# A change to a kernel

A Trainium2 kernel in raw Bass. Each change is traced through the code before it is run; then its result is given, and at the end why.

## The inputs

From the reference program:

~~~python
D_MODEL = 2048
BATCH = 1
SEQ = 256
DEPTH = 1
CHUNK = 64
Q_BLOCK = 128
SB_HEADS = 8
SB_HEAD_DIM = 128
D_SB = SB_HEADS * SB_HEAD_DIM
D_CONV = D_MODEL // 2
CONV_WIDTH = 31
D_FF = 4 * D_MODEL
EPS = 1e-6
IN_SPLITS = (D_SB, D_SB, D_SB, D_CONV, D_CONV, D_MODEL, D_MODEL)
D_IN = sum(IN_SPLITS)
MEM_LEN = 256
RMS_EPS = 1e-6
DN_HEAD_DIM = 128
DN_WIDTH = D_MODEL // 2
DN_HEADS = DN_WIDTH // DN_HEAD_DIM
DN_CONV = 4
DN_CHUNK = 64
RW_HEAD_DIM = 64
RW_WIDTH = D_MODEL - DN_WIDTH
RW_HEADS = RW_WIDTH // RW_HEAD_DIM
RW_DECAY_LORA = 64
RW_AAA_LORA = 64
RW_GATE_LORA = 128
RW_GN_EPS = 64e-5
DN_COLS = 4 * DN_WIDTH + 2 * DN_HEADS
RW_COLS = 3 * RW_WIDTH + RW_DECAY_LORA + RW_AAA_LORA + RW_GATE_LORA
IN_COLS = DN_COLS + RW_COLS
XA_HEADS = 4
XA_HEAD_DIM = 128
XA_WIDTH = XA_HEADS * XA_HEAD_DIM
FFN_HIDDEN = 4 * D_MODEL
_drawn_inputs = setup_inputs
def setup_inputs(seed=0):
    out = dict(first_inputs(seed))
    for name, value in second_inputs(seed + 1).items():
        if name != "x":
            out[name + "_2"] = value
    return out
def setup_inputs(seed=0):
    import zlib
    import numpy as np
    out = dict(_drawn_inputs(seed))
    spreads = {}
    factors = {'g_conv_ln': 3.865,
     'b_conv_ln': 4.654,
     'g_post_mix': 3.362,
     'g_pre_mlp': 3.772,
     'g_post_mlp': 4.06,
     'mix_norm_w_2': 4.854,
     'dn_norm_w_2': 64.0,
     'rw_w2_2': 64.0,
     'rw_a0_2': 5.393,
     'rw_a2_2': 5.964,
     'rw_k_k_2': 64.0,
     'rw_k_a_2': 8.0,
     'rw_ln_w_2': 175.908,
     'rw_ln_b_2': 200.0,
     'xa_norm_w_2': 42.911,
     'mem_norm_w_2': 43.053,
     'ffn_norm_w_2': 35.328,
     'final_norm_w_2': 21.082}
    for name, (base, spread) in spreads.items():
        noise = np.random.default_rng([zlib.crc32(name.encode()), seed]).standard_normal(out[name].shape)
        drawn = base * np.exp(spread * noise) if base else spread * noise
        out[name] = jnp.asarray(drawn.astype(out[name].dtype))
    for name, factor in factors.items():
        out[name] = (out[name] * factor).astype(out[name].dtype)
    return out
~~~

## The kernel

This version passes the check below. Parts that the changes do not touch are left out, as marked.

~~~python
from contextlib import ExitStack
import numpy as np
import concourse.bass as bass
from concourse import mybir
F32 = mybir.dt.float32
F32R = mybir.dt.float32r
ALU = mybir.AluOpType
ACT = mybir.ActivationFunctionType
AX = mybir.AxisListType
P = 128
T = 256
D = 2048
DT = D // P
EPS = 1e-6
PAD = 4
COLS = T + PAD
BW = 256
KG = 4
RING = 4
# ... lines 20 to 47 left out
    before = (i[:, None] < i[None, :]).astype(np.float32)
# ... lines 49 to 62 left out
class Gemm:
    def __init__(self, plan, name, w, k, n0, n, x, kind, dst, x_from=0, bias=None, k0=0, apart=P, norm=None):
        self.name, self.w, self.n0, self.x, self.kind, self.dst = name, w, n0, x, kind, dst
        self.k0, self.x_from, self.bias, self.apart, self.norm = k0, x_from, bias, apart, norm
        self.groups = k // (P * KG)
        self.blocks = n // BW
        self.b0, self.s0, self.sum0, self.sq0 = plan.blocks, plan.slabs, plan.sums, plan.squares
        self.unroll = 4 if self.groups == 1 else 2
        self.turn = self.unroll * self.groups
        plan.blocks += self.blocks
        plan.slabs += self.blocks * self.groups
        plan.sums += self.blocks if kind != "store" else 0
        plan.squares += self.blocks if kind == "relu2" else 0
        plan.stages.append(self)
        assert self.s0 % RING == 0 and self.turn % RING == 0
    def slab(self, i, block, j):
        o = block * self.groups + j
        return o % RING, self.s0 // RING + i * (self.turn // RING) + o // RING, self.s0 + i * self.turn + o
class Steps:
    def __init__(self, sem, names):
        self.sem, self.names, self.n = sem, names, 0
    def at(self, name, r=0):
        return r * len(self.names) + self.names.index(name) + 1
    def done(self, ins, name, r=0):
        self.n += 1
        assert self.at(name, r) == self.n, (name, r, self.names[(self.n - 1) % len(self.names)])
        ins.then_inc(self.sem, 1)
    def wait(self, eng, name, r=0):
        eng.wait_ge(self.sem, self.at(name, r))
class Plan:
    def __init__(self):
        self.blocks = self.slabs = self.sums = self.squares = 0
        self.stages = []
def build_program(nc, a, out):
    plan = Plan()
    ctx = ExitStack()
    with ctx:
# ... lines 100 to 107 left out
        def sem(name):
            return ctx.enter_context(nc.semaphore(name))
# ... lines 110 to 113 left out
        sq = at("sq", [P, 2, T], F32)
        rs = at("rs", [P, T], F32)
        sq_sum = at("sq_sum", [P, T], F32)
        resid = at("resid", [P, DT, T], F32)
        xa_at = top[0]
        xa = at("xa", [P, DT, 2 * T], F32R)
        xb_at = top[0]
        xb = at("xb", [P, DT, 2 * T], F32R)
        work_at = top[0]
        work = at("work", [P, 64, COLS], F32)
# ... lines 124 to 139 left out
        g_glu = Gemm(plan, "glu", w_in, D, 3072, 2048, xb, "normed", (work, TA, PAD), norm=0)
        g_qkv = Gemm(plan, "qkv", w_in, D, 0, 3072, xa, "store", (work, TQ, PAD), bias=V1["b_in"])
        g_gsb = Gemm(plan, "gate_sb", w_in, D, 5120, 2048, xa, "store", (work, TGS, PAD), bias=V1["b_in"] + 40)
        g_gcv = Gemm(plan, "gate_cv", w_in, D, 7168, 2048, xa, "store", (work, TGC, PAD), bias=V1["b_in"] + 56)
        g_sbo = Gemm(plan, "sb_out", a["w_sb_out"], D // 2, 0, D, xb, "mult", (work, TGS, PAD))
# ... lines 145 to 156 stand in the diff
        raw_in = [sem(f"raw_in{n}") for n in range(RING)]
        hi_ready = sem("hi_ready")
        lo_ready = sem("lo_ready")
        slab_used = sem("slab_used")
        half_out = sem("half_out")
        evacuated = sem("evacuated")
        summed = sem("summed")
        squared, rounded, scaled = sem("squared"), sem("rounded"), sem("scaled")
        x_ready = sem("x_ready")
        norm_sq, norm_used, norm_sum = sem("norm_sq"), sem("norm_used"), sem("norm_sum")
        norm_rs, norm_nx, norm_hi = sem("norm_rs"), sem("norm_nx"), sem("norm_hi")
        y_weighted, y_ready, added_dve, added_pool, folded = [sem(n) for n in ("y_weighted", "y_ready", "added_dve", "added_pool",
                                                                                "folded")]
        dve_seq, act_seq = sem("dve_seq"), sem("act_seq")
        glu_sig, glu_u = sem("glu_sig"), sem("glu_u")
        att_z, att_zs, att_ln, att_sp, att_s, att_t = [sem("att_" + n) for n in ("z", "zs", "ln", "sp", "s", "t")]
        att_a, att_vt, att_o, att_hi, att_lo, att_vp = [sem("att_" + n) for n in ("a", "vt", "o", "hi", "lo", "vp")]
        conv_done, merged_hi, merged = sem("conv_done"), sem("merged_hi"), sem("merged")
        gate_sb, gate_cv = sem("gate_sb"), sem("gate_cv")
        ln_sum, ln_mid, ln_sq, ln_var, ln_std = [sem("ln_" + n) for n in ("sum", "mid", "sq", "var", "std")]
        ln_y, ln_sig, ln_f, ln_hi = [sem("ln_" + n) for n in ("y", "sig", "f", "hi")]
        out_ready, out_done = sem("out_ready"), sem("out_done")
        masks_in, mem_in = sem("masks_in"), sem("mem_in")
        mem_sq, mem_sum, mem_rs, mem_hi, kv_out, kv_in = [sem(n) for n in ("mem_sq", "mem_sum", "mem_rs", "mem_hi",
                                                                           "kv_out", "kv_in")]
        MEM, MEM_SQ, MEM_SUM, MEM_RS, ADD_TMP = 32, 48, 50, 51, 52
        seq = {"dve": 0, "act": 0}
        def dve_link(ins):
            seq["dve"] += 1
            ins.then_inc(dve_seq, 1)
# ... lines 187 to 191 left out
        def run_blocks(eng, n, unroll, body, after=None, each=None):
            whole = n // unroll
            if after is None and each is None and whole > 1:
# ... lines 195 to 206 left out
        def load_weights(sp, g, part=0):
            w = g.w.rearrange("(k p) n -> p k n", p=P)
            def one(v, j):
# ... lines 210 to 212 left out
                sp.dma_start(raw[:, slot], w[:, k:k + KG, g.n0 + v * BW:g.n0 + (v + 1) * BW]).then_inc(raw_in[slot], 16)
# ... lines 214 to 220 left out
            def block(i, v):
                first = sp.snap(g.n0 + (i * g.unroll + v) * BW) if not isinstance(i, int) else g.n0 + (i * g.unroll + v) * BW
                for j in range(g.groups):
# ... lines 224 to 226 left out
                    sp.dma_start(raw[:, slot], w[:, k:k + KG, bass.ds(first, BW)]).then_inc(raw_in[slot], 16)
            run_blocks(sp, g.blocks, g.unroll, block)
        def split_hi_one(act, g, j):
            slot, turn, s = g.slab(0, 0, j)
            act.wait_ge(raw_in[slot], turn * 16 + 16)
            act.wait_ge(slab_used, s + 1)
            nc.scalar.activation(hi[:, slot], raw[:, slot], ACT.Copy).then_inc(hi_ready, 1)
        def split_lo_one(dve, g, j):
            slot, turn, s = g.slab(0, 0, j)
            dve.wait_ge(hi_ready, s + 1)
            nc.vector.tensor_tensor(lo[:, slot], raw[:, slot], hi[:, slot].bitcast(F32), ALU.subtract).then_inc(lo_ready, 1)
        def split_hi(act, g, i, v, each=None, left=0):
            for j in range(g.groups - left):
                slot, turn, s = g.slab(i, v, j)
                act.wait_ge(raw_in[slot], turn * 16 + 16)
                act.wait_ge(slab_used, s + 1)
                nc.scalar.activation(hi[:, slot], raw[:, slot], ACT.Copy).then_inc(hi_ready, 1)
                if each:
                    each()
        def take_half(act, g, i, v):
            b = g.b0 + i * g.unroll + v
            par = (g.b0 + v) % 2
            act.wait_ge(slab_used, g.slab(i, v, g.groups - 1)[2] + 1 + RING)
            act.wait_ge(evacuated, b + 2)
            if g.bias is None:
                nc.scalar.activation(half[:, :, :], pg[:, par, :, T:2 * T], ACT.Copy).then_inc(half_out, 1)
            else:
                for t in range(2):
                    c = g.bias + 2 * (i * g.unroll + v) + t
                    ins = nc.scalar.activation(half[:, t], pg[:, par, t, T:2 * T], ACT.Identity,
                                               bias=vec[:, bass.ds(c, 1)])
                ins.then_inc(half_out, 1)
        def gemm_act(act, g, after=None, follows=None, each=None, left=0, after_first=False):
            def block(i, v):
                split_hi(act, g, i, v + 1, each)
                take_half(act, g, i, v)
            run_blocks(act, g.blocks - 1, g.unroll, block, after, each)
            if follows:
                split_hi(act, follows, 0, 0, each, left)
            n = g.blocks - 1
            if after_first:
                after(n)
            take_half(act, g, n // g.unroll, n % g.unroll)
            if after and not after_first:
                after(n)
        def split_lo(dve, g, i, v, each=None, left=0):
# ... lines 273 to 279 left out
        def evacuate(dve, g, i, v):
            t = i * g.unroll + v
            par = (g.b0 + v) % 2
            into, tile, off = g.dst
            dve.wait_ge(half_out, g.b0 + t + 1)
            psum = pg[:, par, :, 0:T]
            place = into[:, bass.ds(tile + 2 * t, 2), off:off + T]
            if g.kind == "store":
                nc.vector.tensor_tensor(place, psum, half[:, :, :], ALU.add).then_inc(evacuated, 1)
                return
            own = g.sum0 + t + 1
            if g.kind in ("add", "mult"):
                nc.vector.tensor_tensor(half[:, :, :], psum, half[:, :, :], ALU.add).then_inc(summed, 1)
                dve.wait_ge(summed, own)
                nc.vector.tensor_tensor(place, place, half[:, :, :],
                                        ALU.add if g.kind == "add" else ALU.mult).then_inc(evacuated, 1)
                return
            if g.kind == "scaled":
                nc.vector.tensor_tensor(half[:, :, :], psum, half[:, :, :], ALU.add).then_inc(summed, 1)
                dve.wait_ge(summed, own)
                dve.wait_ge(mem_rs, 1)
                nc.vector.tensor_tensor(place, half[:, :, :], work[:, MEM_RS, None, PAD:COLS].to_broadcast([P, 2, T]),
                                        ALU.mult).then_inc(evacuated, 1)
                return
            if g.kind == "normed":
                nc.vector.tensor_tensor(half[:, :, :], psum, half[:, :, :], ALU.add).then_inc(summed, 1)
                dve.wait_ge(summed, own)
                norm_rs_dve(dve, g.norm)
                nc.vector.tensor_tensor(place, half[:, :, :], rs[:, None, :].to_broadcast([P, 2, T]),
                                        ALU.mult).then_inc(evacuated, 1)
                return
            own_sq = g.sq0 + t + 1
            nc.vector.tensor_tensor(sq[:, :, :], psum, half[:, :, :], ALU.add).then_inc(summed, 1)
            dve.wait_ge(summed, own)
            norm_rs_dve(dve, g.norm)
            nc.vector.scalar_tensor_tensor(out=sq[:, :, :], in0=sq[:, :, :], scalar=0.0,
                                           in1=rs[:, None, :].to_broadcast([P, 2, T]), op0=ALU.max,
                                           op1=ALU.mult).then_inc(scaled, 1)
            dve.wait_ge(scaled, own_sq)
            nc.vector.tensor_tensor(sq[:, :, :], sq[:, :, :], sq[:, :, :], ALU.mult).then_inc(squared, 1)
            dve.wait_ge(squared, own_sq)
            nc.vector.tensor_copy(place, sq[:, :, :]).then_inc(rounded, 1)
            dve.wait_ge(rounded, own_sq)
            rest = into[:, bass.ds(tile + 2 * t, 2), T:2 * T]
            nc.vector.tensor_tensor(rest, sq[:, :, :], place.bitcast(F32), ALU.subtract).then_inc(evacuated, 1)
        def gemm_dve(dve, g, after=None, follows=None, each=None, left=0):
            def block(i, v):
                split_lo(dve, g, i, v + 1, each)
                evacuate(dve, g, i, v)
            run_blocks(dve, g.blocks - 1, g.unroll, block, after, each)
            if follows:
                split_lo(dve, follows, 0, 0, each, left)
            n = g.blocks - 1
            evacuate(dve, g, n // g.unroll, n % g.unroll)
            if after:
                after(n)
        def gemm_pe(pe, g, after=None, x_tiles=None, of=None, each=None, begun=0):
            def block(i, v, waits=False):
                par = (g.b0 + v) % 2
                k0 = begun if begun and not i and not v else 0
                pe.wait_ge(evacuated, g.b0 + i * g.unroll + v + 1)
                for j in range(g.groups):
                    slot, turn, s = g.slab(i, v, j)
                    pe.wait_ge(hi_ready, s + 1)
                    if waits and of:
                        pe.wait_ge(evacuated, of.b0 + KG // 2 * (j + 1) + 2)
                    elif waits:
                        pe.wait_ge(x_ready, x_tiles + KG * (j + 1))
                    for t in range(2):
                        c = t * g.apart
                        for k in range(k0, KG):
                            kk = g.x_from + j * KG + k
                            nc.tensor.matmul(pg[:, par, t, :], lhsT=hi[:, slot, k, c:c + P], rhs=g.x[:, kk, :],
                                             start=(j == 0 and k == 0), stop=False)
                    pe.wait_ge(lo_ready, s + 1 + RING)
                    for t in range(2):
                        c = t * g.apart
                        for k in range(k0, KG):
                            kk = g.x_from + j * KG + k
                            ins = nc.tensor.matmul(pg[:, par, t, 0:T], lhsT=lo[:, slot, k, c:c + P],
                                                   rhs=g.x[:, kk, 0:T], start=False,
                                                   stop=(j == g.groups - 1 and k == KG - 1))
                    ins.then_inc(slab_used, 1)
# ... lines 363 to 373 stand in the diff
                run_blocks(pe, g.blocks, g.unroll, block, after, each)
        FIRST_SQ = 24
        first_square = lambda k: work[:, FIRST_SQ + k, PAD:COLS]
        def first_act(act, j):
            act.wait_ge(resid_in[j], 16)
            for k in range(4 * j, 4 * j + 4):
                nc.scalar.activation(xb[:, k, 0:T], resid[:, k], ACT.Copy, scale=v1("g_pre_mix", k)).then_inc(first_hi, 1)
                if not k % 4:
                    split_hi_one(act, g_glu, j)
                if not k % 2:
                    nc.scalar.activation(first_square(k), resid[:, k], ACT.Square).then_inc(norm_sq, 2)
        def first_pool(pool):
            total = sq_sum[:, :]
            for k in range(DT):
# ... lines 388 to 391 left out
                else:
                    pool.wait_ge(norm_sq, k + 2)
                if k:
                    pool.wait_ge(norm_used, k)
# ... lines 396 to 398 left out
                ins.then_inc(norm_used, 1)
# ... lines 400 to 407 left out
        def square_tile(act, n, k, src, off, tile0):
            if n or k >= 2:
                act.wait_ge(norm_used, DT * n + k - 1)
            nc.scalar.activation(sq[:, k % 2], src[:, tile0 + k, off:off + T], ACT.Square).then_inc(norm_sq, 1)
# ... lines 412 to 417 left out
        def norm_root(act, n):
            if n in POOLED:
                act.wait_ge(norm_sum, POOLED.index(n) + 1)
            else:
                act.wait_ge(norm_used, DT * (n + 1))
            act_link(nc.scalar.activation(rs[:, :], ps[0][:, 0:T], ACT.Ln, scale=1.0 / D, bias=EPS))
            nc.scalar.activation(rs[:, :], rs[:, :], ACT.Exp, scale=-0.5).then_inc(norm_rs, 1)
# ... lines 425 to 432 left out
        def mem_pool(pool, k):
            if not k:
                pool.wait_ge(mem_in, 16)
# ... lines 436 to 438 left out
            nc.gpsimd.tensor_tensor(square, work[:, MEM + k, PAD:COLS], work[:, MEM + k, PAD:COLS], ALU.mult).then_inc(mem_sq, 1)
            pool.wait_ge(mem_sq, k + 1)
            total = work[:, MEM_SUM, PAD:COLS]
            if k:
                pool.wait_ge(mem_sum, k)
                ins = nc.gpsimd.tensor_tensor(total, total, square, ALU.add)
# ... lines 445 to 461 stand in the diff
            act_link(nc.scalar.activation(rs_mem, ps[1][:, 0:T], ACT.Ln, scale=1.0 / D, bias=EPS))
            nc.scalar.activation(rs_mem, rs_mem, ACT.Exp, scale=-0.5).then_inc(mem_rs, 1)
        def mem_total(pe):
# ... lines 465 to 472 stand in the diff
                if k:
                    pool.wait_ge(norm_used, DT * n + k)
                    ins = nc.gpsimd.tensor_tensor(sq_sum[:, :], sq_sum[:, :], sq[:, k % 2], ALU.add)
                else:
                    if POOLED.index(n):
# ... lines 478 to 483 stand in the diff
        def norm_split_act(act, m, x, tmp=half, k0=0, k1=DT):
            for k in range(k0, k1):
                act.wait_ge(norm_nx, DT * m + k + 1)
                nc.scalar.activation(x[:, k, 0:T], tmp[:, k % 2], ACT.Copy).then_inc(norm_hi, 1)
        def gained_act(act, n, m, gain, k):
            nc.scalar.activation(xa[:, k, 0:T], resid[:, k], ACT.Copy, scale=gain(k)).then_inc(norm_hi, 1)
# ... lines 490 to 508 left out
        def total_later(pe, n, slabs):
            yield from skip(slabs)
            norm_total(pe, n)
            yield
# ... lines 513 to 524 left out
        def norm_pe(pe, n, k0=0, k1=DT):
            for k in range(k0, k1):
                pe.wait_ge(norm_sq, DT * n + k + 1)
                ins = nc.tensor.matmul(ps[0][:, 0:T], lhsT=const("ones"), rhs=sq[:, k % 2],
                                       start=(k == 0), stop=(k == DT - 1))
                ins.then_inc(norm_used, 1)
        def norm_rs_dve(dve, n):
            dve.wait_ge(norm_rs, n + 1)
        def norm_split_dve(dve, m, x, src, off, tile0, gain, x_tiles, tmp=half, k0=0, k1=DT):
            for k in range(k0, k1 + 1):
                if k < k1:
                    if k >= 2:
                        dve.wait_ge(x_ready, x_tiles + k - 1)
# ... lines 538 to 550 left out
        def y_weight_act(act, k, weight):
            y = work[:, YS + k, PAD:COLS]
            nc.scalar.activation(y, y, ACT.Copy, scale=weight(k)).then_inc(y_weighted, 1)
        def y_beside_act(act, g, e, n, weight):
            def after(m):
                if m:
                    act.wait_ge(evacuated, g.b0 + m + 2)
                    for k in (2 * m - 2, 2 * m - 1):
                        y_act(act, e, n, k, weight)
# ... lines 560 to 574 stand in the diff
            nc.vector.tensor_tensor(y4(q), y4(q), rs[:, None, :].to_broadcast([P, 4, T]), ALU.mult).then_inc(y_ready, 1)
        def y_add_dve(dve, e, q):
            dve.wait_ge(y_ready, 4 * e + q + 1)
            nc.vector.tensor_tensor(resid4(q), resid4(q), y4(q), ALU.add).then_inc(added_dve, 1)
        def y_add_pool(pool, e, q):
            pool.wait_ge(y_ready, 4 * e + q + 1)
            nc.gpsimd.tensor_tensor(resid4(q), resid4(q), y4(q), ALU.add).then_inc(added_pool, 1)
# ... lines 582 to 586 left out
        def next_act(act, e, n, q, weight):
            wait_added(act, e, q)
            for k in range(4 * q, 4 * q + 4):
                nc.scalar.activation(xa[:, k, 0:T], resid[:, k], ACT.Copy, scale=weight(k)).then_inc(norm_hi, 1)
            nc.scalar.activation(y4(q), resid4(q), ACT.Square).then_inc(norm_sq, 4)
        def next_dve(dve, m, q, weight):
            for k in range(4 * q, 4 * q + 4):
                gained_dve(dve, m, weight, k)
        def fold(dve, e, n):
            add = nc.vector.tensor_tensor
# ... lines 597 to 599 left out
            for i, (o, x, y) in enumerate(steps):
                if i < 3:
                    dve.wait_ge(norm_sq, DT * n + 4 * i + 8)
                if i:
                    dve.wait_ge(folded, 4 * e + i)
                add(o, x, y, ALU.add).then_inc(folded, 1)
            dve.wait_ge(folded, 4 * e + 4)
            add(sq_sum[:, :], work[:, YS, PAD:COLS], work[:, YS + 1, PAD:COLS], ALU.add).then_inc(norm_used, DT)
# ... lines 608 to 611 left out
        post_mlp_w, mix_w = lambda k: v1("g_post_mlp", k), lambda k: v2("mix_norm_w_2", k)
# ... lines 613 to 661 left out
        def att_act(act, m):
            h = m // 2
            if m % 2 == 0 and h > 0:
                act.wait_ge(att_o, h)
                nc.scalar.activation(xb[:, h - 1, 0:T], ps[3][:, 0:T], ACT.Copy).then_inc(att_hi, 1)
            if h >= SB_H:
                return
            if m % 2 == 0:
# ... lines 670 to 672 left out
                nc.scalar.activation(vt[:, :, :], ps[2][:, 0:T].rearrange("p (a b) -> p a b", a=2),
                                     ACT.Copy).then_inc(att_vt, 1)
# ... lines 675 to 681 left out
        def att_dve(dve, m):
# ... lines 683 to 697 left out
                nc.vector.tensor_tensor(diag(la), diag(la), both("before"), ALU.mult).then_inc(att_sp, 1)
            else:
                dve.wait_ge(att_s, h + 1)
                dve_link(nc.vector.tensor_tensor(zs[:, :], zs[:, :], ps[1][:, 0:3 * P], ALU.subtract))
                nc.vector.tensor_tensor(diag(zs), diag(zs), both("before_big"), ALU.add).then_inc(att_t, 1)
# ... lines 703 to 720 left out
        def ln_act(act, m):
# ... lines 722 to 734 left out
            if m == 5:
                act.wait_ge(ln_f, 1)
                nc.scalar.activation(xb[:, 8:16, 0:T], conv_y, ACT.Copy).then_inc(ln_hi, 1)
        def ln_mid_dve(dve):
            dve.wait_ge(ln_sum, 1)
            nc.vector.scalar_tensor_tensor(out=conv_y, in0=ps[0][:, None, 0:T].to_broadcast([P, 8, T]),
                                           scalar=-1.0 / CV, in1=conv_y, op0=ALU.mult, op1=ALU.add).then_inc(ln_mid, 1)
# ... lines 742 to 762 left out
        def merge_act(act, m):
            if m >= 0:
                act.wait_ge(merged, m + 1)
                nc.scalar.activation(pair(xa, m), pair(gates(TGS), m), ACT.Copy).then_inc(merged_hi, 1)
        def merge_dve(dve, m):
            if m >= 1:
                dve.wait_ge(merged_hi, m)
                nc.vector.tensor_tensor(pair(xa, m - 1, T, 2 * T), pair(gates(TGS), m - 1),
                                        pair(xa, m - 1).bitcast(F32), ALU.subtract).then_inc(x_ready, 2)
            if m < 8:
                dve.wait_ge(evacuated, g_cvo.b0 + m + 3)
                nc.vector.tensor_tensor(pair(gates(TGS), m), pair(gates(TGS), m), pair(gates(TGC), m),
                                        ALU.add).then_inc(merged, 1)
        def blocks_out(eng, g):
            eng.wait_ge(evacuated, g.b0 + g.blocks + 2)
        def v2(name, i=0):
            c = NV1 + V2[name] + i
            return vec[:, c:c + 1]
        w2in = a["w_in_2"]
        DQ, DK, DV, DZ, RR, RK, RV, RL, RG, GA, GB = 0, 8, 16, 24, 32, 40, 48, 56, 57, 58, 59
        g_dn = Gemm(plan, "dn", w2in, D, 0, 1024, xa, "normed", (work, DQ, PAD), norm=4)
# ... lines 784 to 791 left out
        g_xq = Gemm(plan, "xa_q", a["xa_wq_2"], D, 0, 512, xa, "normed", (work, 8, PAD), norm=5)
        g_xo = Gemm(plan, "xa_o", a["xa_wo_2"], 512, 0, D, xb, "add", (resid, 0, 0))
        ff2 = []
# ... lines 795 to 941 left out
        class Trio:
            def __init__(self, name, pe, dve, act, pool=None):
                self.pool = Steps(sem(f"{name}_pool"), pool) if pool else None
                self.pe, self.dve, self.act = (Steps(sem(f"{name}_{e}"), x) for e, x in
# ... lines 946 to 948 left out
        dn_acc, dn_sig, dn_silu = sem("dn_acc"), sem("dn_sig"), sem("dn_silu")
        z_sig, z_done = sem("z_sig"), sem("z_done")
# ... lines 951 to 1027 left out
        def l2_scale(dve, b):
            L2.act.wait(dve, "root", b)
# ... lines 1030 to 1035 left out
        def gates_act(act):
            blocks_out(act, g_gab)
            act.wait_ge(masks_in, 32)
# ... lines 1039 to 1052 left out
        def gates_dve(dve):
            blocks_out(dve, g_gab)
            dve.wait_ge(masks_in, 32)
# ... lines 1056 to 1249 left out
        def dnf_pe(pe):
            yield
            DF.act.wait(pe, "sq")
# ... lines 1253 to 1263 left out
        def dnf_dve(dve):
            yield from skip(3)
            DF.act.wait(dve, "root")
# ... lines 1267 to 1285 left out
        def step_of(gen):
            return lambda: next(gen, None)
# ... lines 1288 to 1295 left out
        lora_in, zeroed = sem("lora_in"), sem("zeroed")
        l_shifted, k_shifted, r_shifted, v_shifted = [sem(n + "_shifted") for n in "lkrv"]
# ... lines 1298 to 1323 left out
        def rwp_pe(pe):
# ... lines 1325 to 1338 left out
            RP.act.wait(pe, "sq")
# ... lines 1340 to 1407 left out
        def rwp_dve(dve):
# ... lines 1409 to 1429 left out
            RP.act.wait(dve, "root")
# ... lines 1431 to 1458 left out
        MATS = [("ba", rw_a, rw_kk), ("ka", work[:, RK:RK + 8, PAD:COLS], rw_kk), ("br", rw_a, work[:, RR:RR + 8, PAD:COLS]),
# ... lines 1460 to 1462 left out
        RW.first = Steps(sem("rw_first"), ["m0a", "m0b"])
# ... lines 1464 to 1474 left out
        def mat(pe, i, r):
            name, left, right = MATS[i]
# ... lines 1477 to 1714 left out
        def rwn_pe(pe):
# ... lines 1716 to 1718 left out
            RN.act.wait(pe, "sq")
# ... lines 1720 to 1740 left out
        def rwn_dve(dve):
# ... lines 1742 to 1746 left out
            RN.act.wait(dve, "root")
# ... lines 1748 to 1769 left out
        def scores_pe(pe, q):
            pe.wait_ge(evacuated, g_xq.b0 + q + 1 + 2)
# ... lines 1772 to 1796 left out
        def xat_beside_pe(pe, n):
            yield
            yield
            norm_total(pe, n)
            yield
            yield
            yield
            pe.wait_ge(kv_in, 16)
            scores_pe(pe, 0)
            yield
            values_pe(pe)
            yield
        def begin_xo_pe(pe):
# ... lines 1810 to 1817 left out
            pe.wait_ge(lo_ready, s + 1 + RING)
# ... lines 1819 to 1904 left out
        def _(pool):
# ... lines 1906 to 1908 left out
            pool.dma_start(masks[:, :, :], a["masks"]).then_inc(masks_in, 16)
            pool.dma_start(al, a["dn_ab"]).then_inc(masks_in, 16)
            pool.dma_start(work[:, MEM:MEM + DT, PAD:COLS], a["mem"]).then_inc(mem_in, 16)
            def mem_pairs(k):
                if k < DT // 2:
                    mem_pool(pool, 2 * k)
                    mem_pool(pool, 2 * k + 1)
            norm_pool(pool, 1, mem_pairs)
# ... lines 1917 to 1924 stand in the diff
                pool.dma_start(rw_lw[h][64:P, :], a["rw_a2_2"][:, 512 * h:512 * h + 512]).then_inc(lora_in, 16)
            for r in range(4):
# ... lines 1927 to 1933 stand in the diff
            norm_pool(pool, 7)
        @block.scalar
        def _(act):
            act.wait_ge(gain_in, 16)
            for j in range(4):
                first_act(act, j)
            def first_norm():
                yield
                norm_root(act, 0)
# ... lines 1943 to 1960 left out
            blocks_out(act, g_gcv)
# ... lines 1962 to 1966 left out
                gate_act(act, TGC, m, gate_cv)
            gemm_act(act, g_sbo, beside_sbo, follows=g_cvo)
            gemm_act(act, g_cvo, lambda m: merge_act(act, m - 1), follows=g_wo)
            merge_act(act, 7)
# ... lines 1971 to 1979 stand in the diff
                yield
                yield
                norm_root(act, 1)
                mem_root_act(act)
# ... lines 1984 to 1986 left out
                next_act(act, 0, 2, 0, pre_mlp_w)
                yield
                yield
                next_act(act, 0, 2, 1, pre_mlp_w)
                yield
                next_act(act, 0, 2, 2, pre_mlp_w)
                yield
                yield
                next_act(act, 0, 2, 3, pre_mlp_w)
                yield
            norms = post_mix()
            gemm_act(act, g_mk, follows=g_mv, each=step_of(norms))
# ... lines 1999 to 2011 stand in the diff
                yield
            gemm_act(act, g_dn, lambda m: conv_act(act, m - 1) if m else None, follows=g_gab, each=step_of(mix_root()))
            gemm_act(act, g_gab, lambda m: conv_act(act, 3), follows=g_vz)
            core = dn_core(act, gates_act, dn_act, dnf_act, rwp_act)
            gemm_act(act, g_vz, lambda v: vz_act(act, v), follows=g_rl, each=step_of(core))
            gemm_act(act, g_rl, lambda m: z_act(act, 3), follows=g_rk, each=step_of(core))
            gemm_act(act, g_rk, lambda m: None if m else lora_act(act), follows=g_rr, each=step_of(core))
            gemm_act(act, g_rr, follows=g_rv, each=step_of(core))
            gemm_act(act, g_rv, follows=g_oa, each=step_of(core))
# ... lines 2021 to 2033 left out
            root = root_later(act, 6, 2)
            for g, n in zip(ff2, ff2[1:] + [None]):
                gemm_act(act, g, squares_beside(act, g, 7, resid, 0, 0) if g is ff2[-1] else None, follows=n,
                         after_first=g is ff2[-1], each=step_of(root) if g is ff2[0] else None)
            norm_act(act, 7, resid, 0, 0, lambda e, k: blocks_out(e, ff2[-1]), DT - 2)
        @block.vector
        def _(dve):
            dve.sem_inc(lo_ready, RING)
            dve.sem_inc(slab_used, RING)
# ... lines 2043 to 2079 left out
                    dve.wait_ge(gate_sb, m + 2)
            gemm_dve(dve, g_sbo, beside_sbo, follows=g_cvo)
            dve.wait_ge(gate_cv, 8)
            gemm_dve(dve, g_cvo, lambda m: merge_dve(dve, m), follows=g_wo)
            merge_dve(dve, 8)
# ... lines 2085 to 2091 stand in the diff
                y_scale_dve(dve, 0, 0, 1)
                yield
                y_add_dve(dve, 0, 0)
                yield
                y_scale_dve(dve, 0, 1, 1)
                yield
                y_scale_dve(dve, 0, 2, 1)
                yield
                y_add_dve(dve, 0, 2)
                yield
                y_scale_dve(dve, 0, 3, 1)
                yield
                for q in range(4):
                    next_dve(dve, 1, q, pre_mlp_w)
                    yield
            norms = post_mix()
            gemm_dve(dve, g_mk, follows=g_mv, each=step_of(norms))
            gemm_dve(dve, g_mv, follows=ff1[0], each=step_of(norms))
            rest_of(norms)
# ... lines 2111 to 2127 stand in the diff
                yield
            def after_qk(m):
# ... lines 2130 to 2135 stand in the diff
            dve_link(nc.vector.tensor_scalar(omka, vec[:, NV1 + V2["rw_k_a_2"]:NV1 + V2["rw_k_a_2"] + 8], -1.0, 1.0,
                                             ALU.mult, ALU.add))
            gemm_dve(dve, g_vz, lambda v: vz_dve(dve, v), follows=g_rl, each=step_of(core))
            def after_lora(m):
                z_dve(dve, 3)
                dve.wait_ge(z_done, 4)
                shift_dve(dve, g_rl, RL, l_shifted, 0)
            gemm_dve(dve, g_rl, after_lora, follows=g_rk, each=step_of(core))
            gemm_dve(dve, g_rk, lambda m: shift_dve(dve, g_rk, RK, k_shifted, m), follows=g_rr, each=step_of(core))
            gemm_dve(dve, g_rr, lambda m: shift_dve(dve, g_rr, RR, r_shifted, m), follows=g_rv, each=step_of(core))
            gemm_dve(dve, g_rv, lambda m: shift_dve(dve, g_rv, RV, v_shifted, m) if m < 3 else None, follows=g_oa, each=step_of(core))
# ... lines 2147 to 2173 left out
        def _(pe):
# ... lines 2175 to 2192 left out
            gemm_pe(pe, g_cvo)
            gemm_pe(pe, g_wo, x_tiles=48)
            def post_mix():
                yield from skip(2)
                norm_total(pe, 1)
                mem_total(pe)
                yield
            norms = post_mix()
            gemm_pe(pe, g_mk, x_tiles=64, each=step_of(norms))
            gemm_pe(pe, g_mv, each=step_of(norms))
            rest_of(norms)
# ... lines 2204 to 2215 stand in the diff
            gemm_pe(pe, g_rl, each=step_of(core))
            gemm_pe(pe, g_rk, each=step_of(core))
            gemm_pe(pe, g_rr, each=step_of(core))
            gemm_pe(pe, g_rv, each=step_of(core))
            rest_of(core)
            for r in range(4):
                rw_pe(pe, r)
            DF.dve.wait(pe, "lo")
            tail = rwn_pe(pe)
            gemm_pe(pe, g_oa, each=step_of(tail))
# ... lines 2226 to 2236 stand in the diff
def kernel(**inputs):
    import numpy as _np
    import concourse.bacc as _bacc
    from concourse import mybir as _mybir
    from concourse.bass_utils import run_bass_kernel_spmd as _run
    def tiles(x):
# ... lines 2243 to 2257 left out
    aps = {k: nc.dram_tensor(k, v.shape, _mybir.dt.from_np(v.dtype), kind="ExternalInput").ap() for k, v in arrays.items()}
    aps["kv"] = nc.dram_tensor("kv", (P, 8, T), F32, kind="Internal").ap()
# ... lines 2260 to 2263 left out
~~~

## The check

Each version is built for the chip and then run in the instruction-level simulator with its race detector on. The run must end, and the outputs must be finite and agree with the reference within bounds. A version can fail by a data race, a semaphore race, a deadlock, NaN or inf, wrong values, a read of memory that it has not written, or a refusal by the build. The simulator fills memory that was never written with NaN and refuses most reads of bytes that still belong to an earlier tile.

## Change 1, to the kernel above

~~~diff
--- before.py
+++ after.py
@@ -145,12 +145,13 @@
         g_cvo = Gemm(plan, "conv_out", a["w_conv_out"], D // 2, 0, D, xb, "mult", (work, TGC, PAD), x_from=8)
         g_wo = Gemm(plan, "w_o", a["w_o"], D, 0, D, xa, "store", (work, 16, PAD))
         g_mk = Gemm(plan, "mem_k", a["xa_wk_2"], D, 0, 512, xb, "scaled", (work, 0, PAD))
-        g_mv = Gemm(plan, "mem_v", a["xa_wv_2"], D, 0, 512, xb, "scaled", (work, 4, PAD))
+        g_mv = Gemm(plan, "mem_v", a["xa_wv_2"], D, 0, BW, xb, "scaled", (work, 4, PAD))
         ff1 = []
         for p in range(FF_PIECES):
             up = Gemm(plan, f"up{p}", a["w_up"], D, p * D, D, xa, "relu2", (xb, 0, 0), norm=2)
             down = Gemm(plan, f"down{p}", a["w_down"], D, 0, D, xb, "add" if p else "store", (work, 16, PAD), k0=p * D)
             ff1 += [up, down]
+        g_mw = Gemm(plan, "mem_v late", a["xa_wv_2"], D, BW, BW, xa, "scaled", (work, 6, PAD))
         consts_in, vecs_in, gain_in = sem("consts_in"), sem("vecs_in"), sem("gain_in")
         first_hi, first_sq = sem("first_hi"), sem("first_sq")
         resid_in = [sem(f"resid_in{n}") for n in range(4)]
@@ -363,11 +364,11 @@
                     if each:
                         each()
             if x_tiles is not None or of:
-                for v in range(g.unroll):
+                for v in range(min(g.unroll, g.blocks)):
                     block(0, v, waits=(v == 0))
                     if after:
                         after(v)
-                rest = g.blocks - g.unroll
+                rest = max(0, g.blocks - g.unroll)
                 run_blocks(pe, rest, g.unroll, lambda i, v: block(i + 1, v),
                            (lambda t: after(t + g.unroll)) if after else None, each)
             else:
@@ -445,17 +446,16 @@
             else:
                 ins = nc.gpsimd.tensor_copy(total, square)
             ins.then_inc(mem_sum, 1)
-        def mem_act(act, k):
-            if not k:
-                act.wait_ge(mem_in, 16)
-                blocks_out(act, g_cvo)
-            nc.scalar.activation(xb[:, k, 0:T], work[:, MEM + k, PAD:COLS], ACT.Copy,
+        def mem_act(act, x, k):
+            nc.scalar.activation(x[:, k, 0:T], work[:, MEM + k, PAD:COLS], ACT.Copy,
                                  scale=v2("mem_norm_w_2", k)).then_inc(mem_hi, 1)
-        def mem_dve(dve, k):
-            dve.wait_ge(mem_hi, k + 1)
-            nc.vector.scalar_tensor_tensor(out=xb[:, k, T:2 * T], in0=work[:, MEM + k, PAD:COLS], scalar=v2("mem_norm_w_2", k),
-                                           in1=xb[:, k, 0:T].bitcast(F32), op0=ALU.mult,
+        def mem_dve(dve, x, k):
+            dve.wait_ge(mem_hi, (DT if x is xa else 0) + k + 1)
+            nc.vector.scalar_tensor_tensor(out=x[:, k, T:2 * T], in0=work[:, MEM + k, PAD:COLS], scalar=v2("mem_norm_w_2", k),
+                                           in1=x[:, k, 0:T].bitcast(F32), op0=ALU.mult,
                                            op1=ALU.subtract).then_inc(x_ready, 1)
+        LATE_AT = (0, 3, 6, 9, 12, 14, 16, 16, 16)
+        late_tiles = lambda m: range(LATE_AT[m], LATE_AT[m + 1])
         def mem_root_act(act):
             rs_mem = work[:, MEM_RS, PAD:COLS]
             act.wait_ge(mem_sum, DT + 1)
@@ -465,8 +465,8 @@
             pe.wait_ge(mem_sum, DT)
             nc.tensor.matmul(ps[1][:, 0:T], lhsT=const("ones"), rhs=work[:, MEM_SUM, PAD:COLS], start=True,
                              stop=True).then_inc(mem_sum, 1)
-        def norm_pool(pool, n, each=None):
-            for k in range(DT):
+        def norm_pool(pool, n, each=None, tiles=DT):
+            for k in range(tiles):
                 if each:
                     each(k)
                 pool.wait_ge(norm_sq, DT * n + k + 1)
@@ -478,6 +478,11 @@
                         pool.wait_ge(norm_sum, POOLED.index(n))
                     ins = nc.gpsimd.tensor_copy(sq_sum[:, :], sq[:, 0])
                 ins.then_inc(norm_used, 1)
+        def norm_last_dve(dve, n):
+            for k in (DT - 2, DT - 1):
+                dve.wait_ge(norm_sq, DT * n + k + 1)
+                dve.wait_ge(norm_used, DT * n + k)
+                nc.vector.tensor_tensor(sq_sum[:, :], sq_sum[:, :], sq[:, k % 2], ALU.add).then_inc(norm_used, 1)
         def norm_total(pe, n):
             pe.wait_ge(norm_used, DT * (n + 1))
             nc.tensor.matmul(ps[0][:, 0:T], lhsT=const("ones"), rhs=sq_sum[:, :], start=True, stop=True).then_inc(norm_sum, 1)
@@ -560,15 +565,41 @@
             return after
         def y_rest_act(act, g, e, n, weight):
             act_link(nc.scalar.activation(small[:, 140:141], const("ones")[:, 0:1], ACT.Ln))
-            if e:
-                split_hi_one(act, g_dn, 2)
             blocks_out(act, g)
             for k in (DT - 2, DT - 1):
                 square_tile(act, n, k, work, PAD, YS)
+            if e:
+                split_hi_one(act, g_mw, 2)
             for k in (DT - 2, DT - 1):
                 y_weight_act(act, k, weight)
-            if e:
-                split_hi_one(act, g_dn, 3)
+        def mix_act(act):
+            split_hi_one(act, g_mw, 3)
+            split_hi_one(act, g_dn, 0)
+            norm_root(act, 3)
+            split_hi_one(act, g_dn, 1)
+            split_hi_one(act, g_dn, 2)
+            for q in range(4):
+                act.wait_ge(slab_used, g_mw.slab(0, 0, q)[2] + 1 + RING)
+                next_act(act, 1, 4, q, mix_w)
+                if not q:
+                    split_hi_one(act, g_dn, 3)
+            take_half(act, g_mw, 0, 0)
+        def mix_dve(dve):
+            norm_last_dve(dve, 3)
+            split_lo_one(dve, g_mw, 2)
+            split_lo_one(dve, g_mw, 3)
+            split_lo_one(dve, g_dn, 0)
+            split_lo_one(dve, g_dn, 1)
+            y_scale_dve(dve, 1, 0, 3)
+            y_add_dve(dve, 1, 0)
+            for q in range(1, 4):
+                if q < 3:
+                    split_lo_one(dve, g_dn, q + 1)
+                y_scale_dve(dve, 1, q, 3)
+                next_dve(dve, 2, q - 1, mix_w)
+                y_add_dve(dve, 1, q)
+            next_dve(dve, 2, 3, mix_w)
+            evacuate(dve, g_mw, 0, 0)
         def y_scale_dve(dve, e, q, n):
             norm_rs_dve(dve, n)
             dve.wait_ge(y_weighted, DT * e + 4 * q + 4)
@@ -1917,8 +1948,10 @@
             for q in (1, 3):
                 y_add_pool(pool, 0, q)
             blocks_out(pool, g_mv)
-            pool.dma_start(a["kv"], work[:, 0:8, PAD:COLS]).then_inc(kv_out, 16)
-            norm_pool(pool, 3)
+            pool.dma_start(a["kv"][:, 0:6], work[:, 0:6, PAD:COLS]).then_inc(kv_out, 16)
+            norm_pool(pool, 3, tiles=DT - 2)
+            blocks_out(pool, g_mw)
+            pool.dma_start(a["kv"][:, 6:8], work[:, 6:8, PAD:COLS]).then_inc(kv_out, 16)
             pool.wait_ge(dn_silu, 12)
             for h in range(2):
                 pool.dma_start(rw_lw[h][0:64, :], a["rw_w2_2"][:, 512 * h:512 * h + 512]).then_inc(lora_in, 16)
@@ -1927,7 +1960,7 @@
                 rw_pool(pool, r)
             RT.act.wait(pool, "y", 3)
             pool.dma_start(rw_g2[:, :], a["rw_g2_2"]).then_inc(lora_in, 16)
-            pool.wait_ge(kv_out, 16)
+            pool.wait_ge(kv_out, 32)
             pool.dma_start(work[:, 0:8, PAD:COLS], a["kv"]).then_inc(kv_in, 16)
             norm_pool(pool, 5)
             norm_pool(pool, 6)
@@ -1971,9 +2004,12 @@
             y_beside = y_beside_act(act, g_wo, 0, 1, post_mix_w)
             def mem_beside(m):
                 y_beside(m)
+                if m == 2:
+                    act.wait_ge(mem_in, 16)
+                    blocks_out(act, g_cvo)
                 if 2 <= m < 6:
                     for k in range(4 * (m - 2), 4 * (m - 1)):
-                        mem_act(act, k)
+                        mem_act(act, xb, k)
             gemm_act(act, g_wo, mem_beside, follows=g_mk)
             def post_mix():
                 y_rest_act(act, g_wo, 0, 1, post_mix_w)
@@ -1999,13 +2035,16 @@
             gemm_act(act, g_mv, follows=ff1[0], each=step_of(norms))
             rest_of(norms)
             root = root_later(act, 2, 3)
-            for g, n in zip(ff1, ff1[1:] + [g_dn]):
-                gemm_act(act, g, y_beside_act(act, g, 1, 3, post_mlp_w) if g is ff1[-1] else None, follows=n,
-                         each=step_of(root) if g is ff1[0] else None, left=2 if n is g_dn else 0, after_first=n is g_dn)
+            y_late = y_beside_act(act, ff1[-1], 1, 3, post_mlp_w)
+            def late_beside(m):
+                y_late(m)
+                for k in late_tiles(m):
+                    mem_act(act, xa, k)
+            for g, n in zip(ff1, ff1[1:] + [g_mw]):
+                gemm_act(act, g, late_beside if g is ff1[-1] else None, follows=n,
+                         each=step_of(root) if g is ff1[0] else None, left=2 if n is g_mw else 0, after_first=n is g_mw)
             y_rest_act(act, ff1[-1], 1, 3, post_mlp_w)
-            norm_root(act, 3)
-            for q in range(4):
-                next_act(act, 1, 4, q, mix_w)
+            mix_act(act)
             def mix_root():
                 yield from skip(3)
                 norm_root(act, 4)
@@ -2085,7 +2124,7 @@
             def mem_beside(m):
                 if 2 <= m < 6:
                     for k in range(4 * (m - 2), 4 * (m - 1)):
-                        mem_dve(dve, k)
+                        mem_dve(dve, xb, k)
             gemm_dve(dve, g_wo, mem_beside, follows=g_mk)
             def post_mix():
                 yield from skip(3)
@@ -2111,17 +2150,13 @@
             def up_fold():
                 fold(dve, 0, 2)
                 yield
-            for g, n in zip(ff1, ff1[1:] + [g_dn]):
-                gemm_dve(dve, g, follows=n, left=2 if n is g_dn else 0, each=step_of(up_fold()) if g is ff1[0] else None)
-            for j in (2, 3):
-                split_lo_one(dve, g_dn, j)
-            y_scale_dve(dve, 1, 0, 3)
-            y_add_dve(dve, 1, 0)
-            for q in range(1, 4):
-                y_scale_dve(dve, 1, q, 3)
-                next_dve(dve, 2, q - 1, mix_w)
-                y_add_dve(dve, 1, q)
-            next_dve(dve, 2, 3, mix_w)
+            def late_beside(m):
+                for k in late_tiles(m):
+                    mem_dve(dve, xa, k)
+            for g, n in zip(ff1, ff1[1:] + [g_mw]):
+                gemm_dve(dve, g, late_beside if g is ff1[-1] else None, follows=n, left=2 if n is g_mw else 0,
+                         each=step_of(up_fold()) if g is ff1[0] else None)
+            mix_dve(dve)
             dve.wait_ge(kv_out, 16)
             def mix_fold():
                 fold(dve, 1, 4)
@@ -2130,6 +2165,8 @@
                 conv_dve(dve, m)
                 if m:
                     silu_dve(dve, m - 1)
+                if m == 2:
+                    dve.wait_ge(kv_out, 32)
             gemm_dve(dve, g_dn, after_qk, follows=g_gab, each=step_of(mix_fold()))
             gemm_dve(dve, g_gab, lambda m: silu_dve(dve, 3), follows=g_vz)
             core = dn_core(dve, gates_dve, dn_dve, dnf_dve, rwp_dve)
@@ -2204,12 +2241,16 @@
             gemm_pe(pe, ff1[0], x_tiles=80, each=step_of(total_later(pe, 2, 4)))
             for n, g in enumerate(ff1[1:]):
                 gemm_pe(pe, g, of=None if n % 2 else ff1[n])
-            norm_total(pe, 3)
+            def late_total():
+                yield
+                norm_total(pe, 3)
+                yield
+            gemm_pe(pe, g_mw, x_tiles=96, each=step_of(late_total()))
             def mix_total():
                 yield from skip(4)
                 norm_total(pe, 4)
                 yield
-            gemm_pe(pe, g_dn, x_tiles=96, each=step_of(mix_total()))
+            gemm_pe(pe, g_dn, x_tiles=112, each=step_of(mix_total()))
             gemm_pe(pe, g_gab)
             core = dn_core(pe, gates_pe, dn_pe, dnf_pe, rwp_pe)
             gemm_pe(pe, g_vz, each=step_of(core))
@@ -2226,11 +2267,11 @@
             rest_of(tail)
             RN.dve.wait(pe, "lo")
             gemm_pe(pe, g_ob)
-            gemm_pe(pe, g_xq, x_tiles=112, each=step_of(xat_beside_pe(pe, 5)))
+            gemm_pe(pe, g_xq, x_tiles=128, each=step_of(xat_beside_pe(pe, 5)))
             xat_pe(pe)
             XA_.dve.wait(pe, "lo1")
             gemm_pe(pe, g_xo, each=lambda: None, begun=2)
-            gemm_pe(pe, ff2[0], x_tiles=128, each=step_of(total_later(pe, 6, 2)))
+            gemm_pe(pe, ff2[0], x_tiles=144, each=step_of(total_later(pe, 6, 2)))
             for n, g in enumerate(ff2[1:]):
                 gemm_pe(pe, g, of=None if n % 2 else ff2[n])
             norm_total(pe, 7)
~~~

### Trace

1. Hunks in order, what each touches.
- Gemm list: `g_mv` shrinks to BW columns (one block, tiles 4 and 5). New `g_mw` follows `ff1`, reads xa, and writes work tiles 6 and 7.
- `gemm_pe`: `min(g.unroll, g.blocks)` and `max(0, ...)`.
- `mem_act`/`mem_dve` take x; the waits on mem_in and g_cvo move to the caller; `LATE_AT` is new.
- `norm_pool` gets `tiles`; `norm_last_dve` is new (sq, sq_sum, norm_used).
- `y_rest_act` is reordered; `mix_act` and `mix_dve` are new (raw/hi/lo slots, xa, half).
- Pool: the kv store is split in two, 0:6 and 6:8, both on kv_out; the later wait becomes 32.
- Act and DVE: late memory tiles run beside the last down gemm, then the mix functions; DVE keeps `wait_ge(kv_out, 16)` and adds 32 at m == 2.
- PE: `g_mw` with x_tiles=96; later x_tiles rise by 16.

2. Do the counters stay aligned? groups = 2048/512 = 4. `g_mv` adds 1 block and 4 slabs; `g_mw` adds 1 and 4. The s0 values stay multiples of 4. ff1 gets the opposite block parity, but `par = (g.b0 + v) % 2` uses b0 everywhere, and g_dn regains its old b0, s0 and sum0. Aligned.

3. One-block trips. For g_mw on PE the head loop runs v=0 and the rest is 0. In act and DVE, `g.blocks - 1` is 0 and n = 0. The body of `run_blocks` is partly left out; a zero count is an ordinary empty trip in what is printed.

4. Does the shorter g_mv starve `post_mix`? On DVE, mk gives 8 calls and mv now gives 4. Step 9 scales y quarter 3, steps 10 to 12 run next_dve 0 to 2, and the last quarter falls to `rest_of`. Act has its norm_root and mem_root at step 3, inside g_mk's first four calls, so evacuate of mk block 0 gets mem_rs. Act's remaining steps depend on DVE scales issued before evacuate of mv. No cycle in the printed steps.

5. Can the late `mem_act` overwrite xa that an up gemm still reads? The first trip is after(0), following `take_half(act, g, 0, 0)` of the last down gemm, which waits slab_used for that gemm's block 0. The Trainium skill (TensorE) states that matmuls complete in program order, so all up matmuls are finished. DVE's half follows through `mem_hi` 16 + k + 1. LATE_AT covers 0-2, 3-5, 6-8, 9-11, 12-13, 14-15: sixteen tiles, and index 8 exists for m = 7. MEM (32 to 47) and MEM_RS (51) lie outside printed ff1 destinations 16 to 31. Closed on printed lines.

6. x_ready: mk ends at 80, up0 at 96, late tiles at 112, mix at 128, xq at 144. The new x_tiles 96, 112, 128 and 144 match. Callers of `norm_split_dve`, if any remain, are left out.

7. Norm 3. Pool does k = 0..13, reaching norm_used 62. `square_tile` k=14 needs 61, k=15 needs 62. DVE waits norm_sq 63 and norm_used 62, adds to reach 63, then waits 64 and 63 and reaches 64. The wait between the two adds covers the same-engine sq_sum dependency. `norm_total` needs 64. Closed.

8. Mix ordering. PE uses mw slabs 0 and 1 (lo from the follows split), then `norm_total(pe, 3)` on the second step; DVE ran norm_last_dve first. Act: hi mw 3, dn 0 (mw slab 0 used), norm_root, dn 1, dn 2 (mw slab 2 used, lo already given by DVE). DVE: lo mw 2, mw 3, dn 0, dn 1, scale 0, add 0; act q=0 then proceeds and issues dn 3; DVE takes dn 2 at q=1 and dn 3 at q=2. No cycle.

9. Does `next_act` write xa too early? Quarter q overwrites tiles 4q..4q+3 and waits `g_mw.slab(0, 0, q)[2] + 1 + RING`, the end of precisely that slab's hi and lo matmuls. Closed by that wait. `take_half(act, g_mw, 0, 0)` waits for every down evacuation before writing half. g_dn block 0 uses the other pg bank from g_mw.

10. kv tiles. The first store is issued after `blocks_out(pool, g_mv)`:
`pool.dma_start(a["kv"][:, 0:6], ...).then_inc(kv_out, 16)`.
The second follows `norm_pool(pool, 3, tiles=DT - 2)` and `blocks_out(pool, g_mw)`:
`pool.dma_start(a["kv"][:, 6:8], ...).then_inc(kv_out, 16)`.
Between them pool waits on norm_sq, norm_used, possibly norm_sum, and evacuated. None carries completion of the first store: nobody waits on kv_out before DVE's 16.

11. DVE runs `evacuate(dve, g_mw, 0, 0)` at the end of `mix_dve`, then `dve.wait_ge(kv_out, 16)`. That evacuation is what releases pool's second store. Can the second store therefore be in flight while DVE waits for 16? Yes: nothing makes pool wait for DVE to pass. Value 16 can come from the first store's 16, from the second store's 16, or from a mixture.

12. Does queue order close it? The Trainium skill's DMA page says two DMAs through one engine are not ordered, and that two DMAs in flight sharing one semaphore let an intermediate threshold pass before the first has landed; it asks for one semaphore per slot in flight. The order "first store, then second" is issue order only. What 16 guards is g_dn's evacuations of blocks 0 to 2 into tiles 0 to 5, which the first store reads.

13. Does the wait of 32 at m == 2 rescue it? It comes after evacuations of blocks 0, 1 and 2, and protects only block 3 (tiles 6 and 7). It is a sound total. Pool's own `wait_ge(kv_out, 32)` before the reload is also sound. masks_in, by contrast, has two DMAs and printed waits only for the total 32, so the ambiguous threshold is peculiar to kv_out's 16.

14. In time, the first store is issued about eight gemms earlier, so its data will almost surely have landed and values would be right. An order-based race detector does not count elapsed time.

15. Weighing: slab, norm, xa and block counts close. The ambiguous 16 on kv_out is the one open fault, present in the order graph on every schedule and met at the start of g_dn. The doubt is whether the detector treats two stores on one pool queue as ordered. The forecast is a semaphore race at `dve.wait_ge(kv_out, 16)`.

Verdict before the run: it fails with a semaphore race (chance of passing: 36 in 100).

### Result

The version failed with a semaphore race.

~~~text
SemaphoreRace: Pool (I-2732) increments semaphore 172:kv_out from 16 to 32 and is not ordered after DVE (I-9955)'s wait for it >= 16, which can be met by Pool (I-2688) (incremented it to 16) and also by this update: on hardware the wait may pass after either.
~~~

## Trying a fix

Step 11 found it: I-2688 is the store of `0:6`, I-2732 that of `6:8`, and I-9955 is DVE's `wait_ge(kv_out, 16)`. The repair must order the second increment after the first; one Pool wait does so without another semaphore. Other printed `kv_out` waits need the total, 32.

~~~diff
--- before.py
+++ after.py
@@ -1952,4 +1952,5 @@
             norm_pool(pool, 3, tiles=DT - 2)
             blocks_out(pool, g_mw)
+            pool.wait_ge(kv_out, 16)
             pool.dma_start(a["kv"][:, 6:8], work[:, 6:8, PAD:COLS]).then_inc(kv_out, 16)
             pool.wait_ge(dn_silu, 12)
~~~

Pool issues the second store only after the first has landed, so its increment follows the one that DVE's wait for 16 counts, and 16 can only mean tiles 0 to 5. The totals of 32 stay as they are. No deadlock arises, since the first store needs nothing from later Pool work. The remaining risk is a fault behind this one, in the late tiles or the left-out users of `work` after `g_dn` starts; the printed counts make that unlikely. Chance of passing: 86 in 100.

The patched version passed the check.

The run confirms that the added wait removes the semaphore race and that no later fault shows in the simulator; the patched version was not run on a chip. It cures the fault and gives up only the chance for the two stores to be in flight together. The statement before the patch that the repair "must order the second increment after the first" is too strong: an order after DVE's wait for 16 would be safe too, and a second semaphore for the `6:8` store, awaited at `m == 2` and before the reload, would also serve.

## Why change 1 failed

The deciding rule: for a wait for at least a count, an increment that the wait did not count is safe when it is ordered after the wait or after the increments that the wait counted. The version with change 1 gave neither order. The Trainium skill's DMA page supplies the hardware side: two DMAs in flight on one semaphore can fill a threshold before the first has landed. Before the change, the one store of `0:8` was the only printed increment of `kv_out`, so 16 had one meaning.

On a chip (not run) the harm would be `g_dn` overwriting tiles 0 to 5 while they are still being stored. The `ff1` gemms lie between the stores, so that needs a very late first store. The code does not exclude it.

The trace in hindsight. The forecast before the first run was right, and for the right cause. Steps 10 to 12 decided it. Recounted: norm_used 62, 63, 64; x_ready 112, 128, 144; eight calls from `g_mk` and four from `g_mv`; the two kv_out increments make 32. Step 14's "about eight gemms earlier" rests on `FF_PIECES`, whose value is left out. Steps 3 and 13 lean on the left-out body of `run_blocks`. The result settles step 15's doubt: the detector does not take two stores on one Pool queue as ordered for this wait. The patched version keeps every hunk of the change and adds one wait, so its pass agrees with steps 2 to 9 in the simulator, though no hunk was tested alone.

To carry over. When one DMA is split into two that keep a shared semaphore, check every wait for less than the total: issue the second DMA only after that wait has passed or after the first DMA's own completion has been awaited, or give each part its own semaphore.
